# A change to a kernel

A Trainium2 kernel in Tile. Each change is traced through the code before it is run; then its result is given, and at the end why.

## The inputs

From the reference program:

~~~python
D_MODEL = 1024
BATCH = 1
SEQ = 256
DEPTH = 2
CTX_LEN = 256
GRID_W = 64
EPS = 1e-6
FOURIER_GROUPS = 4
FOURIER_GD = 64
FOURIER_W = FOURIER_GROUPS * FOURIER_GD
ATT_HEADS = 8
ATT_KV_HEADS = 2
ATT_GROUP = ATT_HEADS // ATT_KV_HEADS
HEAD_DIM = 64
ATT_W = ATT_HEADS * HEAD_DIM
ATT_KV_W = ATT_KV_HEADS * HEAD_DIM
HG_HEADS = 4
HG_DK = 64
HG_DV = 64
HG_W = HG_HEADS * HG_DK
MIX_W = FOURIER_W + ATT_W + HG_W
OFF_FOURIER = 0
OFF_Q = OFF_FOURIER + FOURIER_W
OFF_K = OFF_Q + ATT_W
OFF_V = OFF_K + ATT_KV_W
OFF_FF = OFF_V + ATT_KV_W
OFF_FB = OFF_FF + HG_W
OFF_I = OFF_FB + HG_W
OFF_HQ = OFF_I + HG_W
OFF_G = OFF_HQ + HG_W
PROJ_W = OFF_G + HG_W
D_FF = -(-8 * D_MODEL // (3 * 256)) * 256
ROPE_THETA = 10000.0
Q_BLOCK = 128
HG_CHUNK = 64
N_MIXERS = 2
A_Q_HEADS = 16
A_KV_HEADS = 4
A_HALF_WINDOW = 128
B_GROUPS = ((128, 1), (512, 4), (2048, 16))
B_Q_HEADS = 8
B_KV_HEADS = 2
D_FF_2 = -(-8 * D_MODEL // (3 * 256)) * 256
A_OUT = A_Q_HEADS * HEAD_DIM
RMS_EPS = 1e-6
def setup_inputs(seed=0):
    out = dict(first_inputs(seed))
    for name, value in second_inputs(seed + 1).items():
        if name != "x":
            out[name + "_2"] = value
    return out
def setup_inputs(seed=0):
    import zlib
    import numpy as np
    out = dict(_drawn_inputs(seed))
    spreads = {}
    factors = {'q_norm': 8.0,
     'k_norm': 8.0,
     'hg_norm': 7.557,
     'final_norm': 2.717,
     'norm_mix_2': 4.686,
     'a_sink_2': 64.0,
     'norm_ffn_2': 3.371}
    for name, (base, spread) in spreads.items():
        noise = np.random.default_rng([zlib.crc32(name.encode()), seed]).standard_normal(out[name].shape)
        drawn = base * np.exp(spread * noise) if base else spread * noise
        out[name] = jnp.asarray(drawn.astype(out[name].dtype))
    for name, factor in factors.items():
        out[name] = (out[name] * factor).astype(out[name].dtype)
    return out
~~~

## The kernel

This version passes the check below. Parts that the changes do not touch are left out, as marked.

~~~python
import math
from contextlib import ExitStack
import numpy as np
import concourse.bacc as bacc
import concourse.bass as bass
import concourse.tile as tile
from concourse import mybir
from concourse.bass_utils import run_bass_kernel_spmd
from concourse.masks import make_identity
F32 = mybir.dt.float32
F32R = mybir.dt.float32r
U32 = mybir.dt.uint32
# ... lines 13 to 16 left out
P = 128
D = 1024
KT = D // P
SEQ = 256
D_FF = 2816
PROJ_W = 2304
EPS = 1e-6
FAR = 2.0**60
LEVELS = (1, 2, 4, 8, 16, 32)
A_SLOPES = [2.0 ** (-8.0 * i / 16) for i in range(1, 17)]
B_SLOPES = [2.0 ** (-8.0 * i / 24) for i in range(1, 25)]
def f32(v):
    return float(np.float32(v))
def shape_constants():
# ... lines 31 to 43 left out
    norm = 1.0 / math.sqrt(SEQ * 64)
# ... lines 45 to 55 left out
    dist = np.abs(n[:, None] - n[None])
# ... lines 57 to 59 left out
    dist = np.abs(tok[:, None] - tok[None])
# ... lines 61 to 71 left out
        "k_dist2": f(d_b23),
    }
class Net:
    def __init__(self, ctx, tc, A, out, taps=None, stop=None):
        self.tc, self.nc, self.A, self.out = tc, tc.nc, A, out
        self.taps, self.stop = taps or {}, stop
        self.uid = 0
        self.tail = 2
# ... lines 80 to 85 stand in the diff
        self.cp = pool("const", 1)
        self.wp = pool("weights", 2)
        self.sp = pool("small", 2)
        self.gps = [pool("gates_a", 1), None]
        self.ps = pool("psum", 2, space=PSUM)
    def t(self, pool, shape, dt, tag, bufs=None):
        self.uid += 1
        kw = {} if bufs is None else {"bufs": bufs}
        return pool.tile(list(shape), dt, tag=tag, name=f"{tag}_{self.uid}", **kw)
    def mm_bank(self):
        return self.t(self.ps, [P, 512], F32, "mm", bufs=4)
    def tr_bank(self):
        return self.t(self.ps, [P, 512], F32, "tr", bufs=2)
    def ac_bank(self):
        return self.t(self.ps, [P, 512], F32, "ac", bufs=1)
    def qk_bank(self):
        return self.t(self.ps, [P, 512], F32, "qk", bufs=1)
    def copy(self, out, in_):
        self.flip ^= 1
        if self.flip:
            self.nc.scalar.copy(out, in_)
        else:
# ... lines 108 to 114 stand in the diff
        mm(out, lh, rl, start=False, stop=False)
        mm(out, ll, rh, start=False, stop=stop)
    def tap(self, name, ap):
        if name in self.taps:
            self.nc.sync.dma_start(out=self.taps[name], in_=ap)
    def setup(self):
        nc, A, cp = self.nc, self.A, self.cp
        self.ident = self.t(cp, [P, P], F32, "ident")
        make_identity(nc, self.ident)
        self.ones = self.t(cp, [P, P], F32, "ones")
        nc.vector.memset(self.ones, 1.0)
        self.mhalf = self.t(cp, [P, 16], F32, "mhalf")
        nc.vector.memset(self.mhalf, -0.5)
        self.cs = self.t(cp, [P, 24], F32, "cs")
        self.bcol = self.t(cp, [P, 6, KT], F32, "bcol")
        with self.tc.tile_pool(name="rows", bufs=1) as rp:
            rows = self.t(rp, [64, P], F32, "rows")
# ... lines 132 to 150 left out
    def setup_late(self):
        nc, A = self.nc, self.A
        self.gcol = self.t(self.cp, [P, 32], F32, "gcol")
        with self.tc.tile_pool(name="rows2", bufs=1) as rp:
            rows = self.t(rp, [40, P], F32, "rows2")
# ... lines 156 to 165 left out
    def load(self, pool, name, shape, src, dt=F32):
# ... lines 167 to 174 left out
    def ada_both(self, pool, j, dests, bufs):
        nc, A = self.nc, self.A
        kind = ("sh", "sc", "g")[j % 3]
        ps = [self.qk_bank(), self.ac_bank()]
# ... lines 179 to 196 left out
        for h in range(2):
# ... lines 198 to 200 left out
            if kind == "g":
                bias = self.t(pool, [P, 512], F32, "adabias", bufs=1)
# ... lines 203 to 209 left out
            else:
# ... lines 211 to 219 left out
                for c in range(2):
                    src = out[:, :8].rearrange("p (k c) -> p c k", c=2)[:, c]
                    nc.vector.scalar_tensor_tensor(
                        dests[c][:, 4 * h : 4 * h + 4],
                        src,
                        1.0 if kind == "sc" else 0.0,
                        self.bcol[:, j, 4 * h : 4 * h + 4],
                        op0=ALU.add,
                        op1=ALU.add,
                    )
    def ada_one(self, pool, w, b, j, pairs):
        nc = self.nc
        kind = ("sh", "sc", "g")[j % 3]
        dests = [self.mod_dest(m, j, pool if c == 1 else None) for m, c in pairs]
        accs = [self.t(pool, [P, D], F32, "acc", bufs=2) for _ in pairs]
        brow = self.t(pool, [1, D], F32, "brow", bufs=1)
        nc.sync.dma_start(out=brow, in_=b[j * D : j * D + D].unsqueeze(0))
        for k in range(KT):
            raw = self.t(pool, [P, D], F32, "adaw", bufs=3)
# ... lines 239 to 250 stand in the diff
            if kind == "g":
                for h in range(2):
                    ps = self.ac_bank()
                    s = slice(h * 512, h * 512 + 512)
                    nc.tensor.matmul(ps, self.ones, acc[:, s], start=True, stop=True)
                    nc.scalar.copy(dest[:, s], ps)
            else:
                junk = self.t(pool, [P, P], F32, "colj", bufs=1)
                cols = self.t(pool, [P, KT], F32, "cols", bufs=2)
                for h in range(2):
                    ps = self.ac_bank()
                    for i in range(4):
                        k = 4 * h + i
                        nc.tensor.transpose(
                            ps[:, i * P : i * P + P], acc[:, k * P : k * P + P], self.ident
                        )
                    for i in range(4):
                        k = 4 * h + i
                        nc.scalar.activation(
                            junk, ps[:, i * P : i * P + P], AF.Copy, accum_out=cols[:, k : k + 1]
                        )
                self.col_out(kind, cols, dest)
    def side_jobs(self, jobs=(), rate=0.0):
        self.jobs, self.rate, self.due = list(jobs), rate, 0.0
    def tick(self, all_=False):
        self.due += self.rate
        while self.jobs and (all_ or self.due >= 1.0):
            self.due -= 1.0
            if next(self.jobs[0], "end") == "end":
                self.jobs.pop(0)
    def mod_tiles(self, name, gates=True):
# ... lines 282 to 285 left out
    def mod_dest(self, mods, j, pool=None):
        cols, g, _ = mods
# ... lines 288 to 291 left out
    def fold_gain(self, mods, i, gi):
        self.nc.vector.tensor_mul(
            mods[0][:, 2 * i + 1], mods[0][:, 2 * i + 1], self.gcol[:, gi * 8 : gi * 8 + 8]
        )
    def rstd(self, ss, n, width, tag):
# ... lines 297 to 301 left out
    def row_rstd(self, x, junk):
        nc = self.nc
        ss = self.t(self.sp, [P, 2], F32, "ss")
        for h in range(2):
            hs = slice(h * 512, h * 512 + 512)
# ... lines 307 to 313 left out
    def norm_t(self, pool, res, pair, sh, sc, hT, col0, permute=False):
        nc = self.nc
        hh, hl = hT
        xns = []
        for tt in pair:
            xn = self.t(pool, [P, D], F32, "xn", bufs=2)
            r = self.row_rstd(res[:, tt], xn)
            for h in range(2):
                hs = slice(h * 512, h * 512 + 512)
                nc.vector.tensor_scalar_mul(xn[:, hs], res[:, tt, hs], r)
            xns.append(xn)
        cs = slice(col0, col0 + 256)
        for k in range(0, KT, 2):
            ps = self.tr_bank().rearrange("p (k t) -> p k t", k=2)
            for i in range(2):
                for tt in range(2):
                    nc.tensor.transpose(
                        ps[:, i, tt * P : tt * P + P],
                        xns[tt][:, (k + i) * P : (k + i) * P + P],
                        self.ident,
                    )
            y = self.t(pool, [P, 2, 256], F32, "ynorm", bufs=2)
            for i in range(2):
                src, dst = ps[:, i], y[:, i]
                if permute:
                    src = src.rearrange("p (c b a) -> p c b a", a=4, b=4)
                    dst = dst.rearrange("p (a b c) -> p c b a", a=4, b=4)
                a, b = sc[:, k + i : k + i + 1], sh[:, k + i : k + i + 1]
                if i == 0:
                    nc.vector.tensor_scalar(dst, src, a, b, op0=ALU.mult, op1=ALU.add)
# ... lines 344 to 349 stand in the diff
        for tt in range(4):
            x = self.t(pool, [P, D], F32, "x0", bufs=2)
            nc.sync.dma_start(out=x, in_=srcs[tt // 2][(tt % 2) * P : (tt % 2) * P + P])
            xn = self.t(pool, [P, D], F32, "xn", bufs=2)
            r = self.row_rstd(x, xn)
            nc.vector.tensor_scalar_mul(xn, x, r)
            for k0 in range(0, KT, 4):
                ps = self.tr_bank()
                for k in range(4):
                    nc.tensor.transpose(
                        ps[:, k * P : k * P + P],
                        xn[:, (k0 + k) * P : (k0 + k) * P + P],
                        self.ident,
                    )
                self.copy(xT[:, k0 : k0 + 4, tt], ps.rearrange("p (k t) -> p k t", k=4))
        yield
        hh, hl = hT
        for k in range(KT):
            y = self.t(pool, [P, 4, P], F32, "ynorm", bufs=3)
            for s in range(2):
                a, b = sc[s][:, k : k + 1], sh[s][:, k : k + 1]
                nc.vector.tensor_scalar(
                    y[:, 2 * s : 2 * s + 2], xT[:, k, 2 * s : 2 * s + 2], a, b,
                    op0=ALU.mult, op1=ALU.add,
                )
            self.split(hh[:, k], hl[:, k], y.rearrange("p t q -> p (t q)"))
    def weights(self, w, k0, kn, n0, nw):
        nc = self.nc
        raw = self.t(self.wp, [P, kn, nw], F32, "raw", bufs=3)
        if callable(w):
            for k in range(kn):
                w(raw[:, k], (k0 + k) * P)
        else:
            nc.sync.dma_start(
# ... lines 384 to 394 stand in the diff
        chunks = [(c0, min(2, kn - c0)) for c0 in range(0, kn, 2)]
        ws = {}
        def chunk(ti, c):
            c0, cn = chunks[c]
            if c not in ws:
                ws[c] = self.weights(w, w0 + c0, cn, n0, nw)
            hi, lo = ws[c]
            ts = slice(toks[ti], toks[ti] + P)
            n = nw if widths is None else widths[ti]
            for k in range(cn):
                kk = ktiles[c0 + k]
                self.mm3(
                    acc[ti][:, :n],
                    xh[:, kk, ts],
                    xl[:, kk, ts],
                    hi[:, k, :n],
                    lo[:, k, :n],
# ... lines 412 to 426 stand in the diff
        xh, xl = xT
        acc = [self.mm_bank() for _ in range(nb)]
        ws = {}
        every = slice(0, 512)
        steps = [(c, every) for c in range(KT // 2)]
        if first:
            n = self.nfirst
            steps = [(c, slice(s, s + 256)) for s in (0, 256) for c in range(n)] + steps[n:]
        for c, ts in steps:
            if c not in ws:
                ws[c] = self.weights(w, 2 * c, 2, n0, nb * P)
                self.tick()
            hi, lo = ws[c]
            for f in range(nb):
                fs = slice(f * P, f * P + P)
                for k in range(2):
                    kk = 2 * c + k
                    self.mm3(
                        acc[f][:, ts], hi[:, k, fs], lo[:, k, fs], xh[:, kk, ts], xl[:, kk, ts],
                        start=kk == 0 and ts.start == 0, stop=kk == KT - 1,
                    )
        return acc
    def residual(self, x, gate, ps, n0, nw):
        nc = self.nc
# ... lines 451 to 461 stand in the diff
        nt = len(toks)
        for nf in parts:
            ah = self.t(pool, [P, nf, nt * P], F32R, "acth", bufs=1)
            al = self.t(pool, [P, nf, nt * P], F32R, "actl", bufs=1)
            for c0 in range(0, nf, 4):
                cn = min(4, nf - c0)
                nw = cn * P
                n0 = (f0 + c0) * P
                wide = nt == 4
                if wide:
                    g = self.gemm_t(hT, wg, n0, cn, first=n0 == 0)
                    nw = 512
                else:
                    g = self.gemm(hT, range(KT), wg, 0, n0, nw, toks)
# ... lines 476 to 484 left out
                for i, (a, s) in enumerate(zip(u, sg)):
# ... lines 486 to 490 left out
                    for q in range(cn):
                        nc.tensor.transpose(
                            ps[:, q * P : q * P + P], s[:, q * P : q * P + P], self.ident
                        )
                    ts = slice(i * P, i * P + P)
                    self.split(
                        ah[:, c0 : c0 + cn, ts],
                        al[:, c0 : c0 + cn, ts],
                        ps[:, :nw].rearrange("p (q t) -> p q t", q=cn),
                    )
            while any(g[1][1] is None for g in gates):
                self.tick(all_=True)
            last = f0 + nf == D_FF // P
            if last:
                self.tick(all_=True)
                self.side_jobs()
            ts = [i * P for i in range(nt)]
            step = 2 if last else nt
# ... lines 509 to 516 stand in the diff
        per = 512 // width
        todo = []
        def turn():
            ps_in, hs, ptile, done = todo.pop(0)
            ps = self.tr_bank()
            with self.tc.issue_after(self.last_scores):
                for i in range(4):
                    self.nc.tensor.transpose(
                        ps[:, i * P : i * P + P], ps_in[:, i * P : i * P + P], self.ident
                    )
            src = ps.rearrange("p (h k q) -> p h k q", h=per, k=nkt)
            if (hs.start // per) % self.ev_share == 0:
                self.nc.vector.tensor_copy(ptile[:, hs], src)
            else:
                self.nc.scalar.copy(ptile[:, hs], src)
            if done is not None:
                done()
        for heads, scores, vs, out, before, alt in groups:
            if before is not None:
                before()
            ptile = self.t(pool, [P, 4, nkt, P], F32, "pt", bufs=self.ptbufs)
            def done(ptile=ptile, vs=vs, out=out, alt=alt):
                out(self.pv(ptile, vs, alt))
            for h0 in range(0, 4, per):
                p = self.softmax(pool, scores, heads[h0 : h0 + per], width, sink)
                todo.append((p, slice(h0, h0 + per), ptile, done if h0 + per == 4 else None))
                if len(todo) > self.lag:
                    turn()
        while todo:
            turn()
    def softmax(self, pool, scores, heads, width, sink):
        nc = self.nc
        per = len(heads)
        bank = self.mm_bank()
# ... lines 551 to 558 left out
        if sink is not None:
            nsk = sink[:, heads[0] : heads[0] + per]
# ... lines 561 to 563 left out
        for i in range(per):
            s = slice(i * width, (i + 1) * width)
            nc.scalar.activation(
# ... lines 567 to 569 left out
                scale=-1.0,
# ... lines 571 to 585 left out
        bank = self.qk_bank() if alt else self.ac_bank()
# ... lines 587 to 593 left out
    def heads_out(self, o, mT, kt0, col0, permuted=None):
# ... lines 595 to 606 left out
        nc, A = self.nc, self.A
        self.gain, self.rc, self.rs = {}, {}, {}
# ... lines 609 to 628 left out
        ss = self.t(pool, [P, 8], F32, "hss")[:, :nh]
        nc.vector.reduce_sum(ss, hv(sq), axis=AX.X)
# ... lines 631 to 658 left out
        kv = k.rearrange("p (h d) -> p h d", d=64)
# ... lines 660 to 677 left out
        ps = self.qk_bank()
# ... lines 679 to 683 left out
        ps = self.qk_bank()
# ... lines 685 to 782 left out
        kn = self.t(pool, [P, 2, 2, P], F32, "hkn")
        ps = self.tr_bank()
# ... lines 785 to 842 left out
        ss = self.t(pool, [P, 8], F32, "hss")
        nc.vector.reduce_sum(ss, v(sq), axis=AX.X)
# ... lines 845 to 848 left out
        ps = self.tr_bank()
# ... lines 850 to 859 left out
        nc, A, cp = self.nc, self.A, self.cp
        rows = self.t(pool, [8, P], F32, "lbrows")
# ... lines 862 to 867 left out
        ps = self.tr_bank()
# ... lines 869 to 884 left out
    def mix1(self, hp, pool, l, hT, late=None):
        nc, A = self.nc, self.A
        w = A["w_in"][l]
        ctx_out = l == 0
        allt, xt = [0, 128, 256, 384], [256, 384]
        outt = allt if ctx_out else xt
        seqs = (0, 1) if ctx_out else (1,)
        with self.tc.tile_pool(name=f"rope{l}", bufs=1) as rt:
# ... lines 893 to 898 left out
        es = ExitStack()
# ... lines 900 to 918 left out
        self.tick(all_=True)
# ... lines 920 to 922 left out
        with self.tc.tile_pool(name=f"hg{l}", bufs=2) as hg:
# ... lines 924 to 941 left out
        ksT = self.t(pool, [P, 2, 2, 512], F32R, "ksT", bufs=1)
        acc = self.gemm(hT, range(KT), w, 0, 768, 256, allt)
# ... lines 944 to 947 left out
        qsT = {s: self.t(pool, [P, 8, 256], F32R, "qsT", bufs=len(seqs)) for s in seqs}
        acc = self.gemm(hT, range(KT), w, 0, 256, 512, outt)
# ... lines 950 to 956 left out
        nt, t0 = len(outt), outt[0] // P
        uf = self.t(pool, [P, nt, 256], F32, "uf", bufs=1)
        gs = self.t(pool, [P, nt, 256], F32, "gs", bufs=1)
        acc = self.gemm(hT, range(KT), w, 0, 0, 256, outt)
        for a, tok in zip(acc, outt):
            self.copy(uf[:, tok // P - t0], a[:, :256])
        acc = self.gemm(hT, range(KT), w, 0, 2048, 256, outt)
# ... lines 964 to 968 left out
        mT = self.halves(hp)
# ... lines 970 to 973 left out
        self.ptbufs = 1
        with self.tc.tile_pool(name=f"att{l}", bufs=2) as ap:
# ... lines 976 to 980 left out
            for seq in seqs:
                nk = 512 if seq else 256
                groups = []
# ... lines 984 to 1000 left out
    def halves(self, hp):
        return (
            self.t(hp, [P, KT, 512], F32R, "hh", bufs=1),
            self.t(hp, [P, KT, 512], F32R, "hl", bufs=1),
        )
# ... lines 1006 to 1016 left out
    def diag(self, pool, slopes):
        nc = self.nc
        n = len(slopes)
        dh = self.t(pool, [P, n, P], F32R, "diagh", bufs=3)
        dl = self.t(pool, [P, n, P], F32R, "diagl", bufs=3)
        for i, s in enumerate(slopes):
            nc.scalar.mul(dh[:, i], self.ident, f32(s))
            nc.vector.scalar_tensor_tensor(
                dl[:, i], self.ident, f32(s), dh[:, i].bitcast(F32),
                op0=ALU.mult, op1=ALU.subtract,
            )
        return dh, dl
    def mix_a(self, pool, hT, mT):
        nc, A = self.nc, self.A
        w = A["a_w_in_2"][0]
        toks = [0, 128]
# ... lines 1033 to 1039 stand in the diff
        dist = self.t(pool, [P, 2, 256], F32R, "dist", bufs=1)
        nc.vector.tensor_copy(dist, raw)
        v = self.t(pool, [P, 2, 256], F32, "v", bufs=1)
        ksT = self.t(pool, [P, 2, 4, 256], F32R, "ksT", bufs=1)
        qsT = self.t(pool, [P, 16, 256], F32R, "qsT", bufs=1)
        acc = self.gemm(hT, range(KT), w, 0, 1024, 512, toks)
# ... lines 1046 to 1058 stand in the diff
                def scores(h, dst, kv=kv, qt=qt):
                    mm = nc.tensor.matmul
                    dh, dl = dgs[kv]
                    mm(dst, dh[:, h % 4], dist[:, qt], start=True, stop=False)
                    mm(dst, dl[:, h % 4], dist[:, qt], start=False, stop=False)
                    q = qsT[:, h, qt * P : qt * P + P]
                    for i in range(2):
                        mm(dst, q, ksT[:, i, kv], start=False, stop=i == 1)
                groups.append((
                    range(4 * kv, 4 * kv + 4),
                    scores,
                    [v[:, k, kv * 64 : kv * 64 + 64] for k in range(2)],
                    lambda o, kv=kv, qt=qt: self.heads_out(o, mT, 2 * kv, qt * P),
# ... lines 1072 to 1087 stand in the diff
        nc.vector.tensor_copy(dist[:, 2], raw2)
        v = self.t(pool, [P, 2, 384], F32, "v", bufs=1)
        ksT = self.t(pool, [P, 2, 6, 256], F32R, "ksT", bufs=1)
        qsT = self.t(pool, [P, 24, 256], F32R, "qsT", bufs=1)
        acc = self.gemm(hT, range(KT), w, 0, 1536, 384, toks)
        for i, a in enumerate(acc):
            self.k_store(pool, a[:, :384], 6, ksT[:, :, :, i * P : i * P + P])
# ... lines 1095 to 1100 stand in the diff
            for gs in ((0, 2), (2, 3)):
                n = (gs[1] - gs[0]) * 256
                load = lambda dst, k: nc.sync.dma_start(
                    out=dst.rearrange("p (g c) -> p g c", c=256),
                    in_=wq[kv, k : k + P, gs[0] : gs[1]],
                )
                acc = self.gemm(hT, range(KT), load, 0, 0, n, toks)
                for i, a in enumerate(acc):
# ... lines 1109 to 1115 stand in the diff
            for qt in range(2):
                qs = slice(qt * P, qt * P + P)
                def scores(h, dst, kv=kv, qt=qt, qs=qs):
                    mm = nc.tensor.matmul
                    segs = [
                        (dst[:, :256], dist[:, qt], slice(0, 256)),
                        (dst[:, 256:384], dist[:, 2, :P], qs),
                        (dst[:, 384:], dist[:, 2, P:], qs),
                    ]
                    for g, (o, db, ks) in enumerate(segs):
                        dh, dl = dgs[kv][g]
                        mm(o, dh[:, h % 4], db, start=True, stop=False)
                        mm(o, dl[:, h % 4], db, start=False, stop=False)
                        q = qsT[:, 12 * kv + 4 * g + h % 4, qs]
                        for i in range(2):
                            mm(o, q, ksT[:, i, 2 * g + kv, ks], start=False, stop=i == 1)
                vs = [(k, kv) for k in range(2)] + [(qt, 2 + kv), (qt, 4 + kv)]
                groups.append((
                    range(4 * kv, 4 * kv + 4),
                    scores,
                    [v[:, k, g * 64 : g * 64 + 64] for k, g in vs],
                    lambda o, kv=kv, qt=qt: self.heads_out(o, mT, 2 * kv, qt * P, permuted=qt),
# ... lines 1138 to 1144 stand in the diff
            g = self.t(pool, [P, D], F32, "fing", bufs=1)
            nc.sync.dma_start(out=g, in_=w.partition_broadcast(P))
            for i, tt in enumerate(tts):
                junk = self.t(pool, [P, D], F32, "finj")
                r = self.row_rstd(x[:, tt], junk)
                o = x[:, tt] if dst is None else junk
                nc.vector.scalar_tensor_tensor(o, x[:, tt], r, g, op0=ALU.mult, op1=ALU.mult)
                if dst is not None:
                    nc.sync.dma_start(out=dst[i * P : i * P + P], in_=o)
    def run(self):
        nc, tc, A = self.nc, self.tc, self.A
        tpool = lambda name, bufs=2: tc.tile_pool(name=name, bufs=bufs)
        self.setup()
        es = ExitStack()
        hp = es.enter_context(tpool("hT", 1))
        m0x, m0c = self.mod_tiles("0x"), self.mod_tiles("0c")
        m1x, m1c = self.mod_tiles("1x"), self.mod_tiles("1c")
        b0, b1 = self.mod_tiles("b0"), self.mod_tiles("b1")
# ... lines 1163 to 1168 left out
        hT = self.halves(hp)
# ... lines 1170 to 1179 left out
        with tpool("mix0", 2) as pool:
            self.mask = self.load(pool, "mask", [P, 7, 64], A["k_mask"], U32)
            mT = self.mix1(hp, pool, 0, hT, late=lambda ap: [both(ap, j, 4) for j in (2, 3, 4)])
        self.gps[1] = es.enter_context(tpool("gates_f", 1))
        rp = es.enter_context(tpool("res", 1))
        res = self.t(rp, [P, 2, D], F32, "resx")
        cpool = ExitStack()
        resc = self.t(cpool.enter_context(tpool("resc", 1)), [P, 2, D], F32, "resc")
        reload(resc, res)
        allt, xt = [0, 128, 256, 384], [256, 384]
        rows = [resc[:, 0], resc[:, 1], res[:, 0], res[:, 1]]
        with tpool("ffn0", 1) as pool, tpool("norm", 1) as np_:
            for i, (r, m) in enumerate(((resc, m0c), (res, m0x))):
                s = slice(2 * i, 2 * i + 2)
                self.out_proj(mT, KT, A["w_out"][0], 0, allt[s], rows[s], [m[1][0]] * 2)
                for t in range(2):
                    self.tap(f"mix0_{2 * i + t}", r[:, t])
                self.norm_t(np_, r, (0, 1), m[0][:, 2], m[0][:, 3], mT, 256 * i)
            self.setup_late()
            self.lower_bounds(np_)
            one = lambda *a: self.ada_one(pool, *a)
            jobs = [one(A["w_ada"][0], A["b_ada"][0], 5, [(m0x, 0), (m0c, 1)])]
# ... lines 1202 to 1208 stand in the diff
                if i == 0:
                    hT = self.halves(hp)
                r, m = ((resc, m1c), (res, m1x))[i]
                for t in range(2):
                    self.tap(f"ffn0_{2 * i + t}", r[:, t])
                self.norm_t(np_, r, (0, 1), m[0][:, 0], m[0][:, 1], hT, 256 * i)
            self.ffn(pool, mT, A["w_gate"][0], A["w_up"][0], A["w_down"][0], allt, rows,
                     [m0c] * 2 + [m0x] * 2, (8, 7, 7), after)
        cpool.close()
# ... lines 1218 to 1282 stand in the diff
    arrays = {k: np.asarray(v) for k, v in inputs.items()}
    arrays.update(shape_constants())
    nc = bacc.Bacc("TRN2", target_bir_lowering=False, num_devices=1)
    A = {
        n: nc.dram_tensor(n, a.shape, mybir.dt.from_np(a.dtype), kind="ExternalInput").ap()
        for n, a in arrays.items()
    }
    out = nc.dram_tensor("out_0_dram", (1, SEQ, D), F32, kind="ExternalOutput").ap()
    with tile.TileContext(nc) as tc, ExitStack() as ctx:
        Net(ctx, tc, A, out).run()
    res = run_bass_kernel_spmd(nc, [arrays], core_ids=[0])
    return res.results[0]["out_0_dram"]
~~~

## The check

Each version is built for the chip and then run in the instruction-level simulator with its race detector on. The run must end, and the outputs must be finite and agree with the reference within bounds. A version can fail by a data race, a semaphore race, a deadlock, NaN or inf, wrong values, a read of memory that it has not written, or a refusal by the build. The simulator fills memory that was never written with NaN and refuses most reads of bytes that still belong to an earlier tile. Tile gives a tile its slot at its first write; tiles of one tag take their slots in the order in which the code first writes them, while other ready work may be reordered; a deadlock over slots is found when the kernel is built. The race detector takes semaphore waits and drains, with what follows from them, as order. Queue order serves between TensorE's matmuls and transposes, except in the row-tile case below; on another engine it does not order a compute instruction's write after an earlier compute instruction's read, whatever the distance. It also counts as data races, when nothing orders them, two engines on one PSUM bank and 32-partition quadrant, reads included; two matmuls from different row tiles of one tiling mode into one bank and quadrant; and two Pool instructions in which different Q7 cores both read or both write the same 16 partitions, the cores being counted from each operand's start partition. A wait on an engine's compute instruction covers its earlier compute instructions. Most reads of SBUF or PSUM bytes last written under another tensor's name are refused, padding included.

## Change 1, to the kernel above

~~~diff
--- before.py
+++ after.py
@@ -80,6 +80,9 @@
         self.pbufs = 2
         self.act_share, self.ev_share, self.lag = 2, 2, 3
         self.nfirst = 3
+        self.more, self.odd = None, 0
+        self.pending, self.pend_at = None, 2
+        self.long_tail, self.head = 3, 3
         self.side_jobs()
         self.flip = 0
         pool = lambda name, bufs, **kw: ctx.enter_context(tc.tile_pool(name=name, bufs=bufs, **kw))
@@ -108,7 +111,7 @@
             self.nc.vector.tensor_copy(out, in_)
     def split(self, hi, lo, src):
         self.nc.scalar.copy(hi, src)
-        self.nc.vector.tensor_sub(lo, src, hi.bitcast(F32))
+        return self.nc.vector.tensor_sub(lo, src, hi.bitcast(F32)).ins
     def mm3(self, out, lh, ll, rh, rl, start, stop):
         mm = self.nc.tensor.matmul
         mm(out, lh, rh, start=start, stop=False)
@@ -239,12 +242,14 @@
             nc.sync.dma_start(out=raw, in_=w[k * P : k * P + P, j * D : j * D + D])
             for acc, (_, c) in zip(accs, pairs):
                 s = self.cs[:, c * 8 + k : c * 8 + k + 1]
-                if k == 0:
-                    nc.vector.tensor_scalar_mul(acc, raw, s)
-                else:
-                    nc.vector.scalar_tensor_tensor(
-                        acc, raw, s, acc, op0=ALU.mult, op1=ALU.add
-                    )
+                with self.tc.issue_after(self.anchor):
+                    if k == 0:
+                        nc.vector.tensor_scalar_mul(acc, raw, s)
+                    else:
+                        nc.vector.scalar_tensor_tensor(
+                            acc, raw, s, acc, op0=ALU.mult, op1=ALU.add
+                        )
+                if k > 0:
                     yield
         for acc, dest in zip(accs, dests):
             nc.vector.tensor_add(acc[0:1], acc[0:1], brow)
@@ -344,6 +349,67 @@
                 else:
                     nc.scalar.activation(dst, src, AF.Identity, scale=a, bias=b)
             self.split(hh[:, k : k + 2, cs], hl[:, k : k + 2, cs], y)
+    def norm_row(self, res, tt, sh, sc, hT, permute=False, gain=None):
+        nc, pool = self.nc, self.more
+        hh, hl = hT
+        x = res[:, tt]
+        xn = self.t(pool, [P, D], F32, "xn", bufs=2)
+        halves = [slice(0, 512), slice(512, D)]
+        ss = self.t(self.sp, [P, 4], F32, "ss")
+        for h, hs in enumerate(halves):
+            for i in range(1 if gain is None else 2):
+                if i == 1:
+                    nc.vector.tensor_mul(x[:, hs], x[:, hs], gain[:, hs])
+                nc.scalar.activation(
+                    xn[:, hs], x[:, hs], AF.Square, scale=1 / 32,
+                    accum_out=ss[:, 2 * i + h : 2 * i + h + 1],
+                )
+        r = self.t(self.sp, [P, 2], F32, "rstd")
+        add = dict(op0=ALU.add, op1=ALU.add)
+        nc.vector.tensor_scalar(r[:, :1], ss[:, 0:1], ss[:, 1:2], EPS, **add)
+        if gain is not None:
+            nc.vector.tensor_scalar(
+                r[:, 1:], r[:, :1], EPS, ss[:, 2:3], op0=ALU.mult, op1=ALU.add
+            )
+            nc.vector.tensor_add(r[:, 1:], r[:, 1:], ss[:, 3:4])
+        nr = 1 if gain is None else 2
+        nc.gpsimd.tensor_tensor(r[:, :nr], r[:, :nr], self.mhalf[:, :nr], op=ALU.pow)
+        rn = r[:, nr - 1 : nr]
+        nc.vector.tensor_scalar_mul(xn[:, halves[0]], x[:, halves[0]], rn)
+        nc.scalar.mul(xn[:, halves[1]], x[:, halves[1]], rn)
+        if gain is not None:
+            nc.scalar.mul(x, x, r[:, :1])
+        def turn():
+            for k in range(0, KT, 4):
+                ps = self.tr_bank().rearrange("p (k t) -> p k t", k=4)
+                for i in range(4):
+                    nc.tensor.transpose(ps[:, i], xn[:, (k + i) * P : (k + i) * P + P], self.ident)
+                for j in (0, 2):
+                    y = self.t(pool, [P, 2, P], F32, "ynorm", bufs=2)
+                    for i in range(2):
+                        kk = k + j + i
+                        src, dst = ps[:, j + i], y[:, i]
+                        if permute:
+                            src = src.rearrange("p (c b a) -> p c b a", a=4, b=4)
+                            dst = dst.rearrange("p (a b c) -> p c b a", a=4, b=4)
+                        a, b = sc[:, kk : kk + 1], sh[:, kk : kk + 1]
+                        if i == 0:
+                            nc.vector.tensor_scalar(dst, src, a, b, op0=ALU.mult, op1=ALU.add)
+                        else:
+                            nc.scalar.activation(dst, src, AF.Identity, scale=a, bias=b)
+                    ks = slice(k + j, k + j + 2)
+                    if permute:
+                        v = lambda m: m[:, ks].rearrange("p k (ab c) -> p k ab c", c=16)[
+                            :, :, :, 8 * tt : 8 * tt + 8
+                        ]
+                        self.split(v(hh), v(hl), y.rearrange("p k (ab c) -> p k ab c", c=8))
+                    else:
+                        ts = slice(tt * P, tt * P + P)
+                        self.split(hh[:, ks, ts], hl[:, ks, ts], y)
+        self.run_pending()
+        self.pending = turn
+        if permute and tt == 1:
+            self.run_pending()
     def norm_first(self, pool, srcs, sh, sc, hT):
         nc = self.nc
         xT = self.t(pool, [P, KT, 4, P], F32, "xT")
@@ -384,11 +450,27 @@
                 out=raw,
                 in_=w[k0 * P : (k0 + kn) * P, n0 : n0 + nw].rearrange("(k p) n -> p k n", p=P),
             )
-        hi = self.t(self.wp, [P, kn, nw], F32R, "whi", bufs=3)
-        lo = self.t(self.wp, [P, kn, nw], F32R, "wlo", bufs=3)
-        self.split(hi, lo, raw)
+        pool = self.wp
+        if self.more is not None:
+            self.odd ^= 1
+            if self.odd:
+                pool = self.more
+        hi = self.t(pool, [P, kn, nw], F32R, "whi", bufs=3)
+        lo = self.t(pool, [P, kn, nw], F32R, "wlo", bufs=3)
+        self.anchor = self.split(hi, lo, raw)
         return hi, lo
-    def gemm(self, xT, ktiles, w, w0, n0, nw, toks, bank=None, widths=None):
+    def more_weights(self, name=None):
+        if self.more is not None:
+            self.more_pool.__exit__(None, None, None)
+            self.more = None
+        if name is not None:
+            self.more_pool = self.tc.tile_pool(name=name, bufs=3, side="right")
+            self.more, self.odd = self.more_pool.__enter__(), 0
+    def run_pending(self):
+        if self.pending is not None:
+            f, self.pending = self.pending, None
+            f()
+    def gemm(self, xT, ktiles, w, w0, n0, nw, toks, bank=None, widths=None, after=None):
         xh, xl = xT
         acc = [(bank or self.mm_bank)() for _ in toks]
         kn = len(ktiles)
@@ -412,15 +494,35 @@
                     start=c0 + k == 0,
                     stop=c0 + k == kn - 1,
                 )
-        last = len(chunks) - self.tail
-        for c in range(last):
-            for ti in range(len(toks)):
+        n, nt = len(chunks), len(toks)
+        long = self.more is not None and nt == 2
+        tail = min(n, self.long_tail if long else self.tail)
+        head = 0
+        if self.pending is not None:
+            if long and n > 2:
+                head = min(self.head, n - tail)
+            else:
+                self.run_pending()
+        for ti in range(nt if head else 0):
+            for c in range(head):
+                chunk(ti, c)
+                if ti == 0:
+                    self.tick()
+                if c + 1 == self.pend_at:
+                    self.run_pending()
+            self.run_pending()
+        for c in range(head, n - tail):
+            for ti in range(nt):
                 chunk(ti, c)
             self.tick()
-        for ti in range(len(toks)):
-            for c in range(max(last, 0), len(chunks)):
+        for ti in range(nt):
+            for c in range(n - tail, n):
+                if c == n - 1 and ti == nt - 1:
+                    self.run_pending()
                 chunk(ti, c)
-        for _ in range(min(self.tail, len(chunks))):
+            if after is not None:
+                after(ti, acc[ti])
+        for _ in range(tail):
             self.tick()
         return acc
     def gemm_t(self, xT, w, n0, nb, first=False):
@@ -451,11 +553,13 @@
         tmp = self.t(self.sp, [P, 512], F32, "rtmp")
         nc.vector.tensor_mul(tmp[:, :nw], ps[:, :nw], gate[:, n0 : n0 + nw])
         nc.vector.tensor_add(x[:, n0 : n0 + nw], x[:, n0 : n0 + nw], tmp[:, :nw])
-    def out_proj(self, xT, nk, w, w0, toks, targets, gates):
+    def out_proj(self, xT, nk, w, w0, toks, targets, gates, after=None):
         for n0 in (0, 512):
-            acc = self.gemm(xT, range(nk), w, w0, n0, 512, toks)
-            for a, x, g in zip(acc, targets, gates):
-                self.residual(x, g, a, n0, 512)
+            def done(i, a, n0=n0):
+                self.residual(targets[i], gates[i], a, n0, 512)
+                if n0 and after is not None:
+                    after(i)
+            self.gemm(xT, range(nk), w, w0, n0, 512, toks, after=done)
     def ffn(self, pool, hT, wg, wu, wd, toks, targets, gates, parts, after=None):
         nc = self.nc
         f0 = 0
@@ -509,8 +613,11 @@
             for i in range(0, nt, step):
                 s = slice(i, i + step)
                 rows = [g[1][1] for g in gates[s]]
-                self.out_proj((ah, al), nf, wd, f0, ts[s], targets[s], rows)
-                if last and after is not None:
+                self.out_proj(
+                    (ah, al), nf, wd, f0, ts[s], targets[s], rows,
+                    after if last and nt == 2 else None,
+                )
+                if last and nt == 4:
                     after(i // 2)
             f0 += nf
     def attention(self, pool, groups, nkt, width, sink=None):
@@ -1033,7 +1140,7 @@
         nsk = self.t(pool, [P, 16], F32, "nsk", bufs=1)
         nc.sync.dma_start(out=nsk, in_=A["a_sink_2"][0].partition_broadcast(P))
         nc.vector.tensor_scalar_mul(nsk, nsk, -1.0)
-        raw = self.t(pool, [P, 2, 256], F32, "prob", bufs=self.pbufs)
+        raw = self.t(pool, [P, 2, 256], F32, "knat", bufs=1)
         nc.sync.dma_start(
             out=raw, in_=A["k_dist"].rearrange("(q p) (s n) -> s p q n", p=P, s=2)[0]
         )
@@ -1046,13 +1153,18 @@
         for i, a in enumerate(acc):
             self.k_store(pool, a[:, :256], 4, ksT[:, :, :, i * P : i * P + P])
             self.copy(v[:, i], a[:, 256:])
+        self.more_weights()
+        with self.tc.tile_pool(name="atta", bufs=2) as ap:
+            self.mix_a_heads(pool, ap, hT, mT, dist, ksT, qsT, v, nsk)
+    def mix_a_heads(self, pool, ap, hT, mT, dist, ksT, qsT, v, nsk):
+        nc, w, toks = self.nc, self.A["a_w_in_2"][0], [0, 128]
         dgs = {}
         def before(kv):
             if kv % 2 == 0:
                 acc = self.gemm(hT, range(KT), w, 0, kv * 256, 512, toks)
                 for i, a in enumerate(acc):
                     self.q_split(pool, a, qsT[:, 4 * kv : 4 * kv + 8], i * P)
-            dgs[kv] = self.diag(pool, A_SLOPES[4 * kv : 4 * kv + 4])
+            dgs[kv] = self.diag(ap, A_SLOPES[4 * kv : 4 * kv + 4])
         groups = []
         for kv in range(4):
             for qt in range(2):
@@ -1072,16 +1184,16 @@
                     (lambda kv=kv: before(kv)) if qt == 0 else None,
                     qt == 1,
                 ))
-        self.attention(pool, groups, 2, 256, sink=nsk)
+        self.attention(ap, groups, 2, 256, sink=nsk)
     def mix_b(self, pool, hT, mT):
         nc, A = self.nc, self.A
         w = A["b_w_in_2"][0]
         toks = [0, 128]
-        raw = self.t(pool, [P, 2, 256], F32, "prob", bufs=self.pbufs)
+        raw = self.t(pool, [P, 2, 256], F32, "knat", bufs=1)
         nc.sync.dma_start(
             out=raw, in_=A["k_dist"].rearrange("(q p) (s n) -> s p q n", p=P, s=2)[1]
         )
-        raw2 = self.t(pool, [P, 256], F32, "prob", bufs=self.pbufs)
+        raw2 = self.t(pool, [P, 256], F32, "knat", bufs=1)
         nc.sync.dma_start(out=raw2, in_=A["k_dist2"])
         dist = self.t(pool, [P, 3, 256], F32R, "dist", bufs=1)
         nc.vector.tensor_copy(dist[:, :2], raw)
@@ -1095,6 +1207,11 @@
         acc = self.gemm(hT, range(KT), w, 0, 1920, 384, toks)
         for i, a in enumerate(acc):
             self.copy(v[:, i], a[:, :384])
+        self.more_weights()
+        with self.tc.tile_pool(name="attb", bufs=2) as ap:
+            self.mix_b_heads(pool, ap, hT, mT, dist, ksT, qsT, v)
+    def mix_b_heads(self, pool, ap, hT, mT, dist, ksT, qsT, v):
+        nc, w, toks = self.nc, self.A["b_w_in_2"][0], [0, 128]
         wq = w[:, :1536].rearrange("k (g v c) -> v k g c", g=3, v=2)
         dgs = {}
         def before(kv):
@@ -1109,7 +1226,7 @@
                     h0 = 12 * kv + 4 * gs[0]
                     self.q_split(pool, a[:, :n], qsT[:, h0 : h0 + n // 64], i * P)
             dgs[kv] = [
-                self.diag(pool, B_SLOPES[8 * g + 4 * kv : 8 * g + 4 * kv + 4]) for g in range(3)
+                self.diag(ap, B_SLOPES[8 * g + 4 * kv : 8 * g + 4 * kv + 4]) for g in range(3)
             ]
         groups = []
         for kv in range(2):
@@ -1138,7 +1255,38 @@
                     (lambda kv=kv: before(kv)) if qt == 0 else None,
                     qt == 1,
                 ))
-        self.attention(pool, groups, 4, 512)
+        self.attention(ap, groups, 4, 512)
+    def sides(self, hT):
+        return tuple(h[:, :, :256] for h in hT), tuple(h[:, :, 256:] for h in hT)
+    def mixer_end(self, name, mT, nk, wout, res, m, hT, wf, jobs, rate, hp, nxt):
+        tc, A = self.tc, self.A
+        xr = [res[:, 0], res[:, 1]]
+        toks = [0, 128]
+        self.more_weights(f"more{name}")
+        with tc.tile_pool(name=f"ffn{name}", bufs=1) as pool:
+            gain = None
+            if name == "1":
+                gain = self.t(pool, [P, D], F32, "fing")
+                self.nc.sync.dma_start(out=gain, in_=A["final_norm"].partition_broadcast(P))
+            else:
+                self.fold_gain(m, 1, 2 + int(name[1]))
+            def to_ffn(tt):
+                self.tap(f"mix{name}_{tt}", xr[tt])
+                self.norm_row(res, tt, m[0][:, 2], m[0][:, 3], hT)
+            self.out_proj(mT, nk, wout, 0, toks, xr, [m[1][0]] * 2, to_ffn)
+            self.side_jobs([self.ada_one(pool, *a) for a in jobs], rate)
+            def to_next(tt):
+                if nxt is not None:
+                    m2, li = nxt
+                    if tt == 0:
+                        self.fold_gain(m2, 0, li)
+                        self.buf = self.halves(hp)
+                    self.norm_row(
+                        res, tt, m2[0][:, 0], m2[0][:, 1], self.sides(self.buf)[0],
+                        permute=li == 1, gain=gain,
+                    )
+                self.tap(f"ffn{name}_{tt}", xr[tt])
+            self.ffn(pool, hT, *wf, toks, xr, [m] * 2, (11, 11), to_next)
     def final_norm(self, x, w, tts, dst=None):
         nc, tc = self.nc, self.tc
         with tc.tile_pool(name="fin", bufs=2) as pool:
@@ -1202,7 +1350,7 @@
             for j in range(6):
                 pairs = [(m1x, 0), (m1c, 1)] if j < 2 else [(m1x, 0)]
                 jobs.append(one(A["w_ada"][1], A["b_ada"][1], j, pairs))
-            jobs += [one(A["ada_w_2"][0], A["ada_b_2"][0], j, [(b0, 2)]) for j in range(5)]
+            jobs += [one(A["ada_w_2"][0], A["ada_b_2"][0], j, [(b0, 2)]) for j in range(4)]
             self.side_jobs(jobs, 1.6)
             def after(i):
                 nonlocal hT
@@ -1218,65 +1366,30 @@
         with tpool("mix1", 2) as pool:
             self.mask = self.load(pool, "mask", [P, 7, 64], A["k_mask"], U32)
             mT = self.mix1(hp, pool, 1, hT)
-        xr = rows[2:]
-        self.out_proj(mT, KT, A["w_out"][1], 0, xt, xr, [m1x[1][0]] * 2)
-        for i in range(2):
-            self.tap(f"mix1_{i}", xr[i])
-        if self.stop == "mix1":
+        left, right = self.sides(mT)
+        ada2 = [(A["ada_w_2"][l], A["ada_b_2"][l], j, [(m, 2)])
+                for l, m in ((0, b0), (1, b1)) for j in range(6)]
+        self.mixer_end(
+            "1", right, KT, A["w_out"][1], res, m1x, left,
+            (A["w_gate"][1], A["w_up"][1], A["w_down"][1]), ada2[4:9], 0.75, hp, (b0, 0),
+        )
+        for li, m in enumerate((b0, b1)):
+            if self.stop in ("mix1", "ffn1", "mixb0", "ffnb0"):
+                break
+            left, right = self.sides(self.buf)
+            self.ptbufs, self.qbufs, self.pbufs = 2, 1, (5, 3)[li]
+            with tpool(f"mixb{li}", 2) as pool:
+                (self.mix_a, self.mix_b)[li](pool, left, right)
+            wi = A["ffn_w_in_2"][li]
+            self.mixer_end(
+                f"b{li}", right, (8, 4)[li], A[("a_w_out_2", "b_w_out_2")[li]][0], res, m, left,
+                (wi[:, :D_FF], wi[:, D_FF:], A["ffn_w_out_2"][li]),
+                ada2[9:] if li == 0 else [], 0.45, hp, (b1, 1) if li == 0 else None,
+            )
+        self.more_weights()
+        if self.stop is not None:
             es.close()
             return
-        with tpool("ffn1", 1) as pool:
-            hT = self.halves(hp)
-            with tpool("norm", 1) as np_:
-                self.norm_t(np_, res, (0, 1), m1x[0][:, 2], m1x[0][:, 3], hT, 256)
-            one = lambda *a: self.ada_one(pool, *a)
-            jobs = [one(A["ada_w_2"][0], A["ada_b_2"][0], 5, [(b0, 2)])]
-            jobs += [one(A["ada_w_2"][1], A["ada_b_2"][1], j, [(b1, 2)]) for j in range(3)]
-            self.side_jobs(jobs, 0.5)
-            self.ffn(pool, hT, A["w_gate"][1], A["w_up"][1], A["w_down"][1], xt, xr,
-                     [m1x] * 2, (11, 11))
-        self.final_norm(res, A["final_norm"], (0, 1))
-        for i in range(2):
-            self.tap(f"ffn1_{i}", xr[i])
-        if self.stop == "ffn1":
-            es.close()
-            return
-        for li, (m, win, wout) in enumerate((
-            (b0, A["a_w_in_2"], A["a_w_out_2"][0]),
-            (b1, A["b_w_in_2"], A["b_w_out_2"][0]),
-        )):
-            self.fold_gain(m, 0, li)
-            self.fold_gain(m, 1, 2 + li)
-            buf = self.halves(hp)
-            left = tuple(h[:, :, :256] for h in buf)
-            right = tuple(h[:, :, 256:] for h in buf)
-            self.ptbufs, self.qbufs, self.pbufs = 2, (1, 1)[li], (5, 3)[li]
-            with tpool("norm", 1) as np_:
-                self.norm_t(np_, res, (0, 1), m[0][:, 0], m[0][:, 1], left, 0, permute=li == 1)
-            with tpool(f"mixb{li}", 2) as pool:
-                (self.mix_a, self.mix_b)[li](pool, left, right)
-            self.out_proj(right, 8 if li == 0 else 4, wout, 0, [0, 128], xr, [m[1][0]] * 2)
-            for i in range(2):
-                self.tap(f"mixb{li}_{i}", xr[i])
-            if self.stop == f"mixb{li}":
-                es.close()
-                return
-            with tpool(f"ffnb{li}", 1) as pool:
-                with tpool("norm", 1) as np_:
-                    self.norm_t(np_, res, (0, 1), m[0][:, 2], m[0][:, 3], left, 0)
-                wi = A["ffn_w_in_2"][li]
-                if li == 0:
-                    self.side_jobs(
-                        [
-                            self.ada_one(pool, A["ada_w_2"][1], A["ada_b_2"][1], j, [(b1, 2)])
-                            for j in range(3, 6)
-                        ],
-                        0.4,
-                    )
-                self.ffn(pool, left, wi[:, :D_FF], wi[:, D_FF:], A["ffn_w_out_2"][li], [0, 128],
-                         xr, [m] * 2, (11, 11))
-            for i in range(2):
-                self.tap(f"ffnb{li}_{i}", xr[i])
         self.final_norm(res, A["final_norm_2"], (0, 1), dst=self.out[0])
         es.close()
 def kernel(**inputs):
~~~

### Trace

1. Hunks in order.
 - `__init__`: Python state only.
 - `split` returns the subtract's `.ins`.
 - `ada_one`: accumulate instructions go under `issue_after(self.anchor)`.
 - `norm_row`: tags "xn" (2 × 4096 B) and "ynorm" (2 × 1024 B) in `self.more`, "ss" and "rstd" in `sp`, and two `tr` banks per turn.
 - `weights`: "whi"/"wlo" alternate between `wp` and `more`.
 - `more_weights`, `run_pending`: a right-side pool and a deferred closure.
 - `gemm`: head, middle, tail and an `after` callback. `out_proj`, `ffn`: residual and callbacks inside `gemm`.
 - `mix_a`, `mix_b`: `raw` moves to tag "knat" with bufs=1, and `more` closes before the new pools "atta"/"attb".
 - `mixer_end`, `run`: one shared tail for three mixers; ada jobs are redistributed.

2. `self.anchor` has no initial value. Is it read too early? The first `ada_one` jobs are made in the "ffn0" block. `mix1` layer 0 has run `gemm` by then, hence `weights`, which sets it. The anchor is a vector instruction traced earlier, and so are the slot waits it depends on, so the edge follows trace order.

3. `gemm` numbers with K=1024: n=4 chunks, nt=2, `more` open, so tail=min(4,3)=3. With a pending turn, head=min(3,1)=1: ti=0 takes chunk 0, then `run_pending()`, then ti=1 takes chunk 0. The middle range(1,1) is empty, and the tail takes chunks 1, 2, 3 for each token tile. Every chunk runs once per tile, with start at chunk 0 and stop at chunk 3. For 11 k-tiles, n=6, tail=3, and the middle covers 0..2 when nothing is pending. With 4 k-tiles, n=2 and tail=2; a pending turn would run at once. When `more` is None, tail is 2 as before.

4. Can weight slots jam? The tail or head keeps three chunks alive across two token tiles. They alternate over two pools of three slots, so at most two sit in either pool. No turn, tick or `after` callback allocates "whi" or "wlo". The three live chunks fit.

5. Does ti=0 read columns not yet normalized? `out_proj`, n0=512: `done(0)` adds the residual, then calls `norm_row` for tt=0, which sets `pending`. Before the last chunk of ti=1, `run_pending()` emits turn 0. `done(1)` then sets turn 1. The first gate `gemm` runs ti=0 on columns 0..127 (turn 0 traced), then turn 1, then ti=1. Both 512-column halves of each row have their residual first, since n0=0 finishes before n0=512. The order of definition and use is right.

6. With `permute`, turn 0 writes columns ab*16+0..7 and turn 1 ab*16+8..15, so both are needed by any tile. `if permute and tt == 1: self.run_pending()` runs turn 1 at once. The map: token c*16+b*4+a goes in `y` to a*32+b*8+c, viewed as [2,16,8], and lands at (a*4+b)*16+8*tt+c. The old destination was a*64+b*16+c over 16 values of c; the two agree.

7. `norm_row` arithmetic with gain. The Square with scale 1/32 sums to mean(x²), so v0=mean(x²)+EPS. Column 1 holds v0*EPS + mean((xg)²), whose power −1/2 times xg equals normalizing the first norm's output. Then x becomes xg*v0^(−1/2), the old `final_norm` result. Without gain only `ss` columns 0 and 1 are written and read. The Pool pow touches SBUF only, on 128 partitions. The PSUM readers in `turn` are vector and scalar on one bank, and Tile serializes same-bank accesses from two engines. The Trainium skill's PSUM page says two engines on the same bank and quadrant collide even on reads, so that serialization carries this.

8. "hh"/"hl" have bufs=1 in `hp`. `to_next(0)` takes a new `halves(hp)` in the last down projection. The old tile's readers, among them the out projection (right half) and the gate/up gemms (left half), are all traced earlier. The last down projection reads `acth`/`actl`. Release does not wait on anything later.

9. "xn" has two slots. At `to_next(0)` the two tiles from `to_ffn` already have their transposes traced. Turn 1 of `to_next` for b0 outlives the ffn pool, but it reads `xn`, `y` and the mod columns; `gain` is read only in the immediate part. `more` closes in `mix_a` after the K/V `gemm` that ran it. Its tiles come from pools still open.

10. `mix_b`, "knat" with bufs=1: `raw` and `raw2` share one slot, and `raw`'s only reader, `tensor_copy(dist[:, :2], raw)`, is traced after the DMA into `raw2`. Does this lock? The slot is taken at first write, so `raw2`'s DMA waits for `raw`'s release. That release needs the copy, which depends on `raw`'s DMA and `dist`'s own slot, not on `raw2`. Ready work may be reordered past the waiting DMA, so the copy runs, the slot frees, and the DMA follows. `raw2` is copied to `dist[:, 2]` before later gemms. Any further user of "knat" is in left-out lines; a later user would merely follow.

11. Ada indices. ffn0 makes b0 j 0..3. `ada2[4:9]` is b0 4, 5 and b1 0, 1, 2; `ada2[9:]` is b1 3, 4, 5. Fold of b0's ffn scale (j=4) occurs in mixer "b0", after ffn1 flushed its jobs before the last down projection. `fold_gain(b1, 0, 1)` needs j=1, flushed in ffn1. Gates for the b0 ffn (j=5) and b1's mixer (j=2) exist in time, and b1 j=5 comes in ffnb0. All twelve are produced once.

12. `mixer_end("1", right, ...)` uses token offsets 0, 128 on the upper half, the same bytes as 256, 384. `norm_row` fills the left half, disjoint from `right`. Callback routing: nt=2 calls through `out_proj`, nt=4 through `after(i // 2)`, never both.

13. Space: `more` costs 24576 + 8192 + 2048 = 34816 B. In ffn1, acth+actl are 22528 B against 32768 B in ffn0, which also holds `resc` and a norm pool. Several tag sizes are left out, so a total cannot be formed; the printed parts are of similar size.

14. Weighing. No fault follows from the printed lines. The riskiest access is the shared "knat" slot, closed by the copy's independence from `raw2`. Next is the deferred turn, closed by the `run_pending()` between ti=0 and ti=1. Residual doubt lies in unseen SBUF totals. The forecast is a pass.

Verdict before the run: it passes the check (chance of passing: 75 in 100).

### Result

The version passed the check.

## Why change 1 passed

A near version read memory that it had not written, or went out of bounds:

~~~text
RuntimeError: Attempt to read data for sbuf tensor hh_2509_12856 (id: 1875) accessed memory that's potentially conflicting with
  - hh_1960_10065 (line 97, 
~~~

From that version to this one:

~~~diff
--- before.py
+++ after.py
@@ -409,4 +409,6 @@
         self.run_pending()
         self.pending = turn
+        if permute and tt == 1:
+            self.run_pending()
     def norm_first(self, pool, srcs, sh, sc, hT):
         nc = self.nc
~~~

The riskiest place is the deferred `turn` before the permuted mixer. With `permute`, each token tile fills only 8 of every 16 columns, `8 * tt : 8 * tt + 8`, so 64 of the first 128 columns come from turn 1. If turn 1 stayed pending, the first `gemm` of `mix_b` (n=4, tail 3, head 1) would run `chunk(ti, c)` for ti=0, reading columns 0 to 127 of `hh`, before `self.run_pending()` wrote the rest. `pend_at` is 2, so a head of 1 does not trigger it earlier.

The passing version prevents this with `if permute and tt == 1:` and the `self.run_pending()` below it. The near version differs only by lacking those two lines. Its message shows a read of `hh_2509_12856` touching bytes tied to `hh_1960_10065`, an earlier tile of the same one-slot tag. The message names no reading instruction; that first `gemm` is the likely one. Without `permute`, turn 1 fills columns 128 to 255 only, and the `run_pending()` between ti=0 and ti=1 is enough. The rule is the check's refusal of bytes still belonging to an earlier tile, shown by the message.

On a chip. No chip run of this version is shown, and a pass in the simulator leaves that open.

The trace in hindsight. The forecast was right. Step 6 decided it: both turns interleave within every 16 columns, and the added flush runs turn 1 at once; steps 3 and 5 supply the head of 1 and the deferral that make the flush necessary. The recounts agree: 34816 B for `more`, 22528 B against 32768 B for the activations, and ada slices giving b0 4, 5 and b1 0 to 5. Step 13 could not form the space total because sizes are left out, and step 10 left other users of "knat" open. The pass settles both for the build. The closing step ranked "knat" above the deferred turn, though the near version's fault lay in the deferred turn. It also named only the `run_pending()` between ti=0 and ti=1 as what closes that turn; this holds for the layouts without `permute`, while the permuted turn is closed by the flush of step 6.

To carry over. When a producer is deferred into its consumer's loop, check for each layout, permuted ones included, which columns every deferred part fills, and that no earlier trip reads them before it runs.
